# A change to a kernel

A Trainium2 kernel in raw Bass. Each change is traced through the code before it is run; then its result is given, and at the end why.

## The inputs

From the reference program:

~~~python
D_MODEL = 1024
BATCH = 1
SEQ = 256
DEPTH = 2
DEC_BATCH = 8
DEC_SEQ = 16
PAST_LEN = 512
CHUNK = 64
Q_BLOCK = 128
HEAD_DIM = 64
H_SB = 6
H_FOX = 6
H_DSA = 6
MIX_W = 6 * 64
IDX_HEADS = 4
IDX_DIM = 64
TOPK_MAX = 256
N_BRANCH = 3
D_FF = 2816
ROPE_THETA = 10000.0
EPS = 1e-6
FFN_RES = 0.5
N_MOD = 9
N_NORM = 6
SPLIT_SIZES = (3 * MIX_W, 3 * MIX_W, H_FOX, 3 * MIX_W, IDX_HEADS * IDX_DIM, IDX_DIM, IDX_HEADS, N_BRANCH * D_MODEL)
N_IN = 9 * MIX_W + H_FOX + IDX_HEADS * IDX_DIM + IDX_DIM + IDX_HEADS + N_BRANCH * D_MODEL
kernel_name = 'hybrid_streaming_sb_fox_dsa_step'
_drawn_inputs = setup_inputs
def setup_inputs(seed: int = 0) -> dict:
    key = jax.random.key(seed)
    ks = jax.random.split(key, 21)
    def nrm(k, shape):
        return jax.random.normal(k, shape, dtype=jnp.float32)
    kv_sb = (DEPTH, DEC_BATCH, PAST_LEN, H_SB, HEAD_DIM)
    kv_fox = (DEPTH, DEC_BATCH, PAST_LEN, H_FOX, HEAD_DIM)
    kv_dsa = (DEPTH, DEC_BATCH, PAST_LEN, H_DSA, HEAD_DIM)
    return {
        'x_prompt': nrm(ks[0], (BATCH, SEQ, D_MODEL)),
        'x_sample': nrm(ks[1], (DEC_BATCH, DEC_SEQ, D_MODEL)),
        'cache_sb_k': nrm(ks[2], kv_sb),
        'cache_sb_v': nrm(ks[3], kv_sb),
        'cache_fox_k': nrm(ks[4], kv_fox),
        'cache_fox_v': nrm(ks[5], kv_fox),
        'cache_fox_logf': jax.nn.log_sigmoid(1.0 + 0.5 * nrm(ks[6], (DEPTH, DEC_BATCH, PAST_LEN, H_FOX))),
        'cache_dsa_k': nrm(ks[7], kv_dsa),
        'cache_dsa_v': nrm(ks[8], kv_dsa),
        'cache_dsa_kidx': nrm(ks[9], (DEPTH, DEC_BATCH, PAST_LEN, IDX_DIM)),
        'c_prompt': nrm(ks[10], (BATCH, D_MODEL)),
        'c_sample': nrm(ks[11], (DEC_BATCH, D_MODEL)),
        'norm_g': 1.0 + 0.05 * nrm(ks[12], (DEPTH, N_NORM, D_MODEL)),
        'w_ada': nrm(ks[13], (DEPTH, D_MODEL, N_MOD * D_MODEL)) * (0.5 * D_MODEL ** -0.5),
        'b_ada': 0.02 * nrm(ks[14], (DEPTH, N_MOD * D_MODEL)),
        'ffn_w_in': nrm(ks[15], (DEPTH, 2, D_MODEL, 2 * D_FF)) * D_MODEL ** -0.5,
        'ffn_w_out': nrm(ks[16], (DEPTH, 2, D_FF, D_MODEL)) * D_FF ** -0.5,
        'w_in': nrm(ks[17], (DEPTH, D_MODEL, N_IN)) * D_MODEL ** -0.5,
        'b_forget': 1.0 + 0.1 * nrm(ks[18], (DEPTH, H_FOX)),
        'w_branch': nrm(ks[19], (DEPTH, N_BRANCH, MIX_W, D_MODEL)) * MIX_W ** -0.5,
        'w_out': nrm(ks[20], (DEPTH, D_MODEL, D_MODEL)) * D_MODEL ** -0.5,
    }
def setup_inputs(seed=0):
    import zlib
    import numpy as np
    out = dict(_drawn_inputs(seed))
    spreads = {}
    factors = {}
    for name, (base, spread) in spreads.items():
        noise = np.random.default_rng([zlib.crc32(name.encode()), seed]).standard_normal(out[name].shape)
        drawn = base * np.exp(spread * noise) if base else spread * noise
        out[name] = __import__('jax').numpy.asarray(drawn.astype(out[name].dtype))
    for name, factor in factors.items():
        out[name] = (out[name] * factor).astype(out[name].dtype)
    return out
~~~

## The kernel

This version passes the check below. Parts that the changes do not touch are left out, as marked.

~~~python
import concourse.bass as bass
from concourse import mybir
from contextlib import ExitStack, contextmanager
ALU = mybir.AluOpType
ACT = mybir.ActivationFunctionType
AXX = mybir.AxisListType.X
F32 = mybir.dt.float32
P = 128
D = 1024
KD = D // P
NPROMPT = 256
NB = 8
NT = 16
NSAMPLE = NB * NT
T = NPROMPT + NSAMPLE
TT = T // P
DEPTH = 2
PAST = 512
KEYS = PAST + NT
PC = PAST // P
NH = 6
HD = 64
NPAIR = NH // 2
MIX = NH * HD
NBR = 3
SB, FOX, DSA = range(NBR)
# ... lines 27 to 33 left out
TOPK_P = NPROMPT // 4
TOPK_S = KEYS // 4
NEG = -1e30
TAKEN = -3e38
COL_QKV = [0, 3 * MIX, 6 * MIX + NH]
COL_F = 6 * MIX
# ... lines 40 to 47 stand in the diff
U_IN = [N_ADA0, 0]
# ... lines 49 to 55 left out
UNITS = U_OUT[1] + N_OUT
# ... lines 57 to 62 stand in the diff
            return ctx.enter_context(nc.sbuf_tensor(name, [P, width], F32))
        def sem(name):
            return ctx.enter_context(nc.semaphore(name))
        X = sb("X", KD * T)[:, :].rearrange("p (k t) -> p k t", k=KD)
# ... lines 67 to 69 left out
        RING = sb("RING", 2 * 4096)
        QKT = sb("QKT", NBR * 2 * NPAIR * NPROMPT)[:, :].rearrange(
            "p (r i a t) -> p r i a t", r=NBR, i=2, a=NPAIR)
        QBLK = sb("QBLK", NBR * NPAIR * NB * 32)[:, :].rearrange(
            "p (r a b c) -> p r a b c", r=NBR, a=NPAIR, b=NB)
        OTR = sb("OT", NBR * NPAIR * T)
        OT = OTR[:, :].rearrange("p (g t) -> p g t", t=T)
# ... lines 77 to 79 left out
        MASKS = sb("MASKS", 3 * 2 * NPROMPT)[:, :].rearrange("p (r q k) -> p r q k", r=3, q=2)
        IDENT = sb("IDENT", P)
# ... lines 82 to 86 left out
        BSB = sb("BSB", KEYS)
# ... lines 88 to 92 left out
        DMB = sb("DMB", 2 * NPROMPT)[:, :].rearrange("p (q k) -> p q k", q=2)
        QC = sb("QC", 2 * 96)[:, :].rearrange("p (s c) -> p s c", s=2)
        OU = sb("OU", P)
        ST = sb("ST", 64)
# ... lines 97 to 101 left out
        def qr(off, n):
            return QR[:, off:off + n]
# ... lines 104 to 112 left out
        QK = qr(0, NBR * TT * 2 * MIX).rearrange("p (r t c) -> p r t c", r=NBR, t=TT)
        VT = qr(6912, NBR * TT * MIX).rearrange("p (r t c) -> p r t c", r=NBR, t=TT)
        QX = 10368
# ... lines 116 to 121 stand in the diff
        KI2 = OTR[:, o:o + TT * P].rearrange("p (t c) -> p t c", t=TT); o += TT * P
        KIC = OTR[:, o:o + PC * NB * HD].rearrange("p (c w) -> p c w", c=PC); o += PC * NB * HD
# ... lines 124 to 129 left out
        KITP = qr(o, NPROMPT); o += NPROMPT
        assert o <= 6912
# ... lines 132 to 143 stand in the diff
        def by_parity(ap, h, heads, width):
# ... lines 145 to 148 left out
        PS = ctx.enter_context(nc.psum_tensor("PS", [P, 8, 512], F32))
        g_s = nc.dram_tensor("scr_g_sample", (NB * NH, KEYS), F32, kind="Internal").ap()
        g_p = nc.dram_tensor("scr_g_prompt", (NH, NPROMPT), F32, kind="Internal").ap()
        m_s = nc.dram_tensor("scr_mask_sample", (NSAMPLE, KEYS), F32, kind="Internal").ap()
# ... lines 153 to 170 left out
        qk_ready, qk_free = sem("qk_ready"), sem("qk_free")
# ... lines 172 to 176 left out
        msk_ready, msk_stored = sem("msk_ready"), sem("msk_stored")
        s_ready, z_ready, e_ready = sem("ps_ready"), sem("pz_ready"), sem("pe_ready")
        p_done, pt_ready, pt_copied = sem("p_probs_ready"), sem("ppt_ready"), sem("ppt_copied")
        po_ready, po_copied = sem("ppo_ready"), sem("ppo_copied")
        k_full = [sem("k_full0"), sem("k_full1")]
        v_full = [sem("v_full0"), sem("v_full1")]
        k_used, o_ready, o_free = sem("k_used"), sem("o_ready"), sem("o_free")
        pv_ready, ou_ready = sem("pv_ready"), sem("ou_ready")
        kt_ready, kt_free = sem("kt_ready"), sem("kt_free")
# ... lines 186 to 192 stand in the diff
        block = ctx.enter_context(nc.Block())
        def settle(eng):
            eng.sem_inc(settled, 1)
        @contextmanager
        def loop(eng, start, end):
            settle(eng)
            with eng.Fori(start, end) as i:
                yield i
        def chained(eng, chain):
            n = [0]
            def begin():
                settle(eng)
                eng.sem_clear(chain)
                n[0] = 0
            def link(ins):
                n[0] += 1
                ins.then_inc(chain, 1)
                eng.wait_ge(chain, n[0])
            return begin, link
        def sample_cols(ap):
            return ap[:, :, NPROMPT:T].rearrange("p k (b t) -> p k b t", b=NB)
        @contextmanager
# ... lines 215 to 230 stand in the diff
                         t["x_prompt"].rearrange("o (t p) d -> p (o t) d", p=P)).then_inc(in_x, 16)
            sp.dma_start(qr(2048, 1024), t["x_sample"].rearrange("b t d -> (b t) d")).then_inc(in_x, 16)
# ... lines 233 to 235 left out
            sp.dma_start(IDENT[:, :], t["k_ident"]).then_inc(in_k, 16)
            sp.dma_start(ROPE, t["k_rope"]).then_inc(in_k, 16)
            sp.dma_start(BSB[0:96, :], t["k_bsb"]).then_inc(in_k, 16)
# ... lines 239 to 257 left out
            def swiglu_weights(l, f, before, beside=None):
# ... lines 259 to 283 left out
                with loop(sp, 1, 4) as mp:
                    sp.wait_ge(half_used, l * 8 + mp + 4 * f)
# ... lines 286 to 292 stand in the diff
                sp.dma_start(BF[:, :], t["b_forget"][bass.ds(l, 1), :].to_broadcast([P, NH])).then_inc(bf_full, 16)
# ... lines 294 to 337 left out
                sp.dma_start(g_s, GX[0:48, :]).then_inc(g_stored, 16)
                sp.wait_ge(g_ready, l * 2 + 2)
                sp.dma_start(g_p, RSTD[0:NH, 0:NPROMPT]).then_inc(g_stored, 16)
                def gates(g):
# ... lines 342 to 398 stand in the diff
                w = t["w_out"][l].rearrange("(k p) n -> p k n", p=P)
# ... lines 400 to 406 left out
        def _(pe):
# ... lines 408 to 411 left out
            for g in range(6):
                pe.wait_ge(xt_free, g + 1)
                for j in range(4):
                    k, tt = 4 * (g % 2) + j, g // 2
# ... lines 416 to 484 left out
            def swiglu_out(l, f):
                u = U_OUT[f]
                pe.wait_ge(gu_free, l * 44 + (22 * f + 24))
                with loop(pe, 0, 4) as mp:
                    for half in range(2):
                        full(l, u + half, mp)
                        w = ring((u + half) % 2, NFF // 2, 256)
                        for m in range(2):
                            if half == 0:
                                pe.wait_ge(y_free, l * 24 + mp * 2 + (Y_BASE[f] + m + 1))
                            for k in range(NFF // 2):
                                mm = pe.matmul(PS[:, m, 0:T], w[:, k, m * P:(m + 1) * P],
                                               HID[:, half * (NFF // 2) + k, :],
                                               start=(half == 0 and k == 0), stop=(half == 1 and k == NFF // 2 - 1))
                            if half == 1:
# ... lines 500 to 506 stand in the diff
                for a in range(N_ADA0):
# ... lines 508 to 538 left out
                def gate_tile(n, bank):
                    u = U_GATE + n // 3
                    if n % 3 == 0:
                        full(l, u)
                    if n >= 2 and bank < 4:
                        pe.wait_ge(gate_taken, l * 24 + n - 1)
                    w = ring(u % 2, KD, MIX)
                    for k in range(KD):
                        mm = pe.matmul(PS[:, bank, 0:T], w[:, k, (n % 3) * P:(n % 3 + 1) * P], H[:, k, :],
                                       start=(k == 0), stop=(k == KD - 1))
                    mm.then_inc(gate_ready, 1)
                for n in range(GATES[0]):
                    gate_tile(n, n % 2)
                pe.wait_ge(rope_done, l + 1)
# ... lines 553 to 560 stand in the diff
                            mm.then_inc(qk_ready, 1)
# ... lines 562 to 564 left out
                for tt in range(2):
                    pe.wait_ge(it_free, l * 8 + (tt + 1))
                    for a in range(2):
                        pe.transpose(PS[:, 5 + tt, a * P:(a + 1) * P], IDX[:, tt, a * P:(a + 1) * P], IDENT[:, :])
                    pe.transpose(PS[:, 5 + tt, 2 * P:3 * P], KI2[:, tt, :], IDENT[:, :]).then_inc(it_ready, 1)
# ... lines 570 to 574 left out
                pe.transpose(PS[:, 6, 0:P], KI2[:, 2, :], IDENT[:, :]).then_inc(it_ready, 1)
                pe.wait_ge(ki_full, l * 64 + 64)
                for bp in range(4):
                    pe.wait_ge(it_free, l * 8 + (5 + bp))
# ... lines 579 to 585 stand in the diff
# ... lines 586 to 591 left out
                for h in range(IH):
# ... lines 593 to 599 left out
                    if h in (1, 2):
                        pe.wait_ge(relu_ready, l * 6 + 1)
# ... lines 602 to 610 stand in the diff
# ... lines 611 to 618 left out
                for it in range(6):
# ... lines 620 to 637 left out
                    for h in range(NH):
                        for kt in range(2):
                            mm = pe.matmul(PS[64 * (h % 2):64 * (h % 2) + 64, 7, (h // 2) * P:(h // 2 + 1) * P],
                                           VT[:, r, kt, h * HD:(h + 1) * HD],
                                           PTP[:, (h % 2) * NPAIR + h // 2, kt, :],
# ... lines 643 to 699 stand in the diff
# ... lines 700 to 730 left out
        def _(act):
# ... lines 732 to 767 left out
            def take_y(l, i, base):
                for m in range(KD):
                    act.wait_ge(y_ready, l * 24 + (base + m + 1))
# ... lines 771 to 777 stand in the diff
# ... lines 778 to 808 left out
                def take_gate(n, bank):
                    act.wait_ge(gate_ready, l * 24 + (n + 1))
                    A(G[:, n, :], PS[:, bank, 0:T], ACT.Sigmoid).then_inc(gate_taken, 1)
                act.wait_ge(p_free, l * 30 + 33)
                for name, r, src in (("sb_k", SB, QK), ("sb_v", SB, VT), ("fox_k", FOX, QK), ("fox_v", FOX, VT),
# ... lines 814 to 819 left out
                    act.dma_start(t[f"o_{name}_p"][l].rearrange("o (t p) h d -> p (o t) (h d)", p=P),
                                  src[:, r, 0:2, cols]).then_inc(stored, 16)
                    act.dma_start(t[f"o_{name}_s"][l].rearrange("b t h d -> (b t) (h d)"), src[:, r, 2, cols]).then_inc(stored, 16)
                act.dma_start(t["o_dsa_kidx_p"][l].rearrange("o (t p) d -> p (o t) d", p=P), IDX[:, 0:2, IH * HD:IH * HD + HD]).then_inc(kidx_stored, 16)
                act.dma_start(t["o_dsa_kidx_s"][l].rearrange("b t d -> (b t) d"), IDX[:, 2, IH * HD:IH * HD + HD]).then_inc(kidx_stored, 16)
# ... lines 825 to 835 stand in the diff
                                link(A(QBLK[0:64, r, :, :, 0:NT], src[0:64], ACT.Copy))
                                A(QBLK[64:128, r, :, :, NT:2 * NT], src[64:128], ACT.Copy).then_inc(qk_free, 1)
                            n += 1
                act.wait_ge(qip_zero, l + 1)
                for tt in range(2):
                    act.wait_ge(it_ready, l * 8 + (tt + 1))
                    begin()
                    link(A(QIT[:, :, tt * P:(tt + 1) * P], PS[:, 5 + tt, 0:2 * P].rearrange("p (a t) -> p a t", a=2), ACT.Copy))
                    A(KITP[:, tt * P:(tt + 1) * P], PS[:, 5 + tt, 2 * P:3 * P], ACT.Copy).then_inc(it_free, 1)
                act.wait_ge(it_ready, l * 8 + 3)
                begin()
                for par in range(2):
                    s = slice(64 * par, 64 * par + 64)
                    for h in range(IH):
                        dst = QIP[s, h, :].rearrange("p (i c) -> p i c", c=160)[:, :, NT * par:NT * par + NT]
                        src = PS[s, 5, h * P:(h + 1) * P].rearrange("p (i z t) -> p i z t", z=2, t=NT)[:, :, par, :]
# ... lines 852 to 857 left out
                src = PS[:, 6, 0:P].rearrange("p (i z t) -> p i z t", z=2, t=NT)
# ... lines 859 to 863 left out
                for n in range(6):
# ... lines 865 to 869 left out
                    else:
                        A(RL[:, 0:KEYS].rearrange("p (s k) -> p s k", s=2), PS[:, 4 + 2 * (n % 2):6 + 2 * (n % 2), 0:264],
                          ACT.Relu, scale=1 / 16).then_inc(relu_ready, 1)
# ... lines 873 to 880 stand in the diff
                    act.wait_ge(z_ready, l * 6 + (it + 1))
                    if r == SB:
# ... lines 883 to 892 left out
                    for g in range(3):
                        act.wait_ge(pt_ready, l * 18 + (3 * it + g + 1))
                        A(PTP[:, 2 * g:2 * g + 2, :, :], PS[:, 5 + (3 * it + g) % 2, :].rearrange("p (h k q) -> p h k q", h=2, k=2),
                          ACT.Copy).then_inc(pt_copied, 1)
# ... lines 897 to 922 stand in the diff
# ... lines 923 to 927 left out
            for g in range(6):
                act.wait_ge(xt_ready, 6 + g + 1)
                k0, tt = 4 * (g % 2), g // 2
# ... lines 931 to 936 left out
        def _(dve):
            begin, link = chained(dve, vch)
# ... lines 939 to 1038 left out
            def reverse_product(out, factors, zero):
# ... lines 1040 to 1057 stand in the diff
                V.tensor_copy(BG[:, :], PS[:, 7, 0:120]).then_inc(bg_free, 1)
# ... lines 1059 to 1085 left out
                reverse_scan(GX[0:48, 0:KEYS - 1], GS[0:48, 1:KEYS], ZERO[0:48, 1:KEYS], 0).then_inc(g_ready, 1)
                link(V.memset(RSTD[0:NH, NPROMPT - 1:NPROMPT], 0.0))
                reverse_scan(RSTD[0:NH, 0:NPROMPT - 1], VAR[0:NH, 1:NPROMPT], ZERO[0:NH, 1:NPROMPT], 0).then_inc(g_ready, 1)
                dve.wait_ge(g_stored, l * 32 + 32)
                for tt in range(TT):
# ... lines 1091 to 1097 stand in the diff
                    link(V.tensor_copy(QI2[:, :, z * HD:(z + 1) * HD], IDX[:, 2, 0:IH * HD].rearrange("p (h d) -> p h d", h=IH)))
                dve.sem_inc(dup_ready, 1)
                V.memset(QIP, 0.0).then_inc(qip_zero, 1)
                for qt in range(2):
# ... lines 1102 to 1106 left out
                    for h in range(1, IH):
                        ins = V.scalar_tensor_tensor(out=ISC[:, 0:256], in0=by_parity(RL, h, IH, 256), scalar=w[:, h:h + 1],
                                                     in1=ISC[:, 0:256], op0=ALU.mult, op1=ALU.add)
# ... lines 1110 to 1116 stand in the diff
                begin()
# ... lines 1118 to 1131 stand in the diff
                    r, qt = it // 2, it % 2
                    begin()
# ... lines 1134 to 1136 left out
                    for z in range(2):
                        S = PS[:, 2 * z:2 * z + 2, :].rearrange("p b (h k) -> p (b h) k", h=2)[:, 0:NPAIR, :]
                        bias = (MASKS[:, 0, qt, :], None, DMB[:, qt, :])[r]
                        bias = GB[:, z::2, :] if r == FOX else bias[:, None, :].to_broadcast([P, NPAIR, NPROMPT])
# ... lines 1141 to 1144 left out
                    if r == SB:
# ... lines 1146 to 1149 left out
                        V.tensor_tensor(EP[:, :, 0:NPROMPT - 1], EP[:, :, 0:NPROMPT - 1], ZP[:, :, 0:NPROMPT - 1],
                                        ALU.mult).then_inc(p_done, 1)
                        dve.wait_ge(p_done, l * 6 + (it + 1))
                    else:
# ... lines 1154 to 1156 left out
                        link(V.reciprocal(ST[:, 16:16 + NH], ST[:, 8:8 + NH]))
# ... lines 1158 to 1223 stand in the diff
                        dve.wait_ge(br_ready, l * 24 + m * 3 + (n + 1))
                        g = G[:, m + n * KD, :]
                        dst = MG[:, m, :] if n == 0 else MGT
                        V.tensor_tensor(dst, PS[:, n, 0:T], g, ALU.mult).then_inc(br_free, 1)
# ... lines 1228 to 1278 left out
~~~

## The check

Each version is built for the chip and then run in the instruction-level simulator with its race detector on. The run must end, and the outputs must be finite and agree with the reference within bounds. A version can fail by a data race, a semaphore race, a deadlock, NaN or inf, wrong values, a read of memory that it has not written, or a refusal by the build. The simulator fills memory that was never written with NaN and refuses most reads of bytes that still belong to an earlier tile. The race detector takes semaphore waits and drains, with what follows from them, as order. Queue order serves between TensorE's matmuls and transposes, except in the row-tile case below; on another engine it does not order a compute instruction's write after an earlier compute instruction's read, whatever the distance. It also counts as data races, when nothing orders them, two engines on one PSUM bank and 32-partition quadrant, reads included; two matmuls from different row tiles of one tiling mode into one bank and quadrant; and two Pool instructions in which different Q7 cores both read or both write the same 16 partitions, the cores being counted from each operand's start partition. A wait on an engine's compute instruction covers its earlier compute instructions. Most reads of SBUF or PSUM bytes last written under another tensor's name are refused, padding included.

## Change 1, to the kernel above

~~~diff
--- before.py
+++ after.py
@@ -40,8 +40,10 @@
 COL_IDX = 9 * MIX + NH
 NIDX = IH * HD + HD + IH
 COL_GATE = COL_IDX + NIDX
-GATES = [6, 8, 9, 16]
-GATE_AT = [16, 18, 20, 21, 22, 23, 24]
+GATES = [6, 8, 9]
+GATE_AT = [9, 10, 11, 12, 13, 14, 15]
+GATE_STEP = {s: GATE_AT[6] + s for s in range(9)}
+ROUND_STEP = {s: 2 for s in range(8)}
 N_IN, N_OUT, N_PROJ, N_GATE, N_BRANCH, N_WOUT = 11, 8, 10, 8, 4, 2
 N_ADA = 18
 N_ADA0 = 6
@@ -57,6 +59,7 @@
 assert UNITS % 2 == 0
 Y_BASE = [0, 2 * KD, KD]
 NSTEP = NB * NBR
+assert TOPK_P % 8 == 0 and TOPK_S // 8 == 2 * NB
 def program(nc, t):
     with ExitStack() as ctx:
         def sb(name, width):
@@ -116,6 +119,9 @@
         GS, GX, LFC = qr(QX, KEYS), qr(QX + KEYS, KEYS), qr(QX + 2 * KEYS, PC * 48)
         RT = qr(QX, 2304)
         RL, ISC, WK = qr(QX, 1024), qr(QX + 1024, KEYS), qr(QX + 1024 + KEYS, KEYS)
+        KNT = [RING[:, 3072:4096], RING[:, 7168:8192]]
+        KNT = [KNT[r // 2][:, (r % 2) * MIX:(r % 2 + 1) * MIX].rearrange("p (a t) -> p a t", a=NPAIR) for r in range(NBR)]
+        WKS = RING[:, 7168 + MIX:7168 + MIX + KEYS]
         M8 = ST[:, 56:64]
         IDX = OTR[:, 0:TT * NIDX].rearrange("p (t c) -> p t c", t=TT)
         o = TT * NIDX
@@ -132,12 +138,13 @@
         ZP, EP, LP = (qr(i * 1536, 1536).rearrange("p (h k) -> p h k", h=NH) for i in range(3))
         PTP = qr(3 * 1536, 1536).rearrange("p (h k q) -> p h k q", h=NH, k=2)
         GB = qr(QX, 1536).rearrange("p (h k) -> p h k", h=NH)
-        KC = qr(0, 3840).rearrange("p (s c w) -> p s c w", s=2, c=PC + 1)
-        VC = qr(3840, 3840).rearrange("p (s c w) -> p s c w", s=2, c=PC + 1)
-        KT = qr(7680, NPAIR * KEYS).rearrange("p (a k) -> p a k", a=NPAIR)
-        o = 7680 + NPAIR * KEYS
-        ZS, ES0, ES1, LS, BFX, BDX = (qr(o + i * KEYS, KEYS) for i in range(6))
+        KC = qr(0, 3072).rearrange("p (s c w) -> p s c w", s=2, c=PC)
+        VC = qr(3072, 3840).rearrange("p (s c w) -> p s c w", s=2, c=PC + 1)
+        KT = qr(6912, NPAIR * KEYS).rearrange("p (a k) -> p a k", a=NPAIR)
+        o = 6912 + NPAIR * KEYS
+        ZS, ES0, ES1, LS, BX0, BX1 = (qr(o + i * KEYS, KEYS) for i in range(6))
         ES = (ES0, ES1)
+        BX = (BX0, BX1)
         PTS = qr(o + 6 * KEYS, 480).rearrange("p (c q) -> p c q", q=96)
         o += 6 * KEYS + 480
         assert o <= 12960
@@ -186,7 +193,7 @@
         qc_ready, ss_ready, zs_ready, es_ready = sem("qc_ready"), sem("ss_ready"), sem("zs_ready"), sem("es_ready")
         ps_ready = sem("sprobs_ready")
         st_ready, st_copied = sem("st_ready"), sem("st_copied")
-        bfx_full, bdx_full = sem("bfx_full"), sem("bdx_full")
+        bx_full = [sem("bx_full0"), sem("bx_full1")]
         gate_ready, gate_taken = sem("gate_ready"), sem("gate_taken")
         br_ready, br_free, mg_ready = sem("br_ready"), sem("br_free"), sem("mg_ready")
         out_ready, out_stored = sem("out_ready"), sem("out_stored")
@@ -215,16 +222,6 @@
         def by_two(eng, start, end):
             with loop(eng, start // 2, end // 2) as half:
                 yield half * 2
-        def sweep(eng, step):
-            step(0, 0)
-            step(0, 1)
-            with by_two(eng, 0, NB - 2) as b0:
-                for j in range(2, 8):
-                    step(b0, j)
-            for j in range(2, 6):
-                step(NB - 2, j)
-        def has(b0, j):
-            return not isinstance(b0, int) or 0 <= b0 * NBR + j < NSTEP
         @block.sync
         def _(sp):
             sp.dma_start(qr(0, 2048).rearrange("p (t d) -> p t d", t=2),
@@ -286,7 +283,7 @@
                     load(u, ffn_out(l, f, u, mp, 0))
                     sp.wait_ge(y_ready, l * 24 + mp * 2 + Y_BASE[f])
                     load(u + 1, ffn_out(l, f, u + 1, mp, 1))
-            with sp.Fori(0, DEPTH) as l:
+            for l in range(DEPTH):
                 sp.wait_ge(bg_free, l + 1)
                 sp.dma_start(BGR[0:72, :], t["b_ada"][l].rearrange("(m p) -> m p", p=P)).then_inc(bg_full, 16)
                 sp.dma_start(BGR[72:120, :], t["norm_g"][l].rearrange("n (k p) -> (n k) p", p=P)).then_inc(bg_full, 16)
@@ -342,57 +339,62 @@
                     u = U_GATE + g
                     sp.wait_ge(gate_ready, l * 24 + 3 * (g - 1))
                     load(u, by_k(u, w, COL_GATE + g * MIX, MIX))
-                for g in range(2, 7):
+                for g in range(2, 4):
                     gates(g)
                 sp.wait_ge(g_stored, l * 32 + 32)
                 sp.wait_ge(is_done, l + 1)
                 sp.dma_start(GB, g_p.rearrange("(o h) k -> o h k", o=1).to_broadcast([P, NH, NPROMPT])).then_inc(gb_full, 16)
-                sp.wait_ge(msk_ready, l * 3 + 3)
-                sp.dma_start(m_s, WK).then_inc(msk_stored, 16)
-                gates(7)
+                gates(4)
+                gates(5)
                 sp.wait_ge(stored, l * 208 + 208)
                 settle(sp)
                 sp.wait_ge(po_copied, l * 6 + 6)
-                sp.wait_ge(msk_stored, l * 16 + 16)
                 settle(sp)
-                def load_keys(b0, j):
-                    b, r = b0 + j // 3, j % 3
-                    st = l * NSTEP + b0 * 3 + j
+                def load_keys(s):
+                    r, b = divmod(s, NB)
                     ck = t[("cache_sb_k", "cache_fox_k", "cache_dsa_k")[r]]
-                    nk = t[("o_sb_k_s", "o_fox_k_s", "o_dsa_k_s")[r]]
-                    sp.wait_ge(k_used, st + 1)
+                    sp.wait_ge(k_used, l * NSTEP + s + 1)
                     settle(sp)
-                    sp.dma_start(KC[:, j % 2, 0:PC, :],
-                                 ck[l, b].rearrange("(c p) h d -> p c (h d)", p=P)).then_inc(k_full[j % 2], 16)
-                    sp.dma_start(KC[0:NT, j % 2, PC, :], nk[l, b].rearrange("t h d -> t (h d)")).then_inc(k_full[j % 2], 16)
+                    sp.dma_start(KC[:, s % 2, :, :],
+                                 ck[l, b].rearrange("(c p) h d -> p c (h d)", p=P)).then_inc(k_full[s % 2], 16)
                     if r != SB:
-                        sp.wait_ge(zs_ready, st)
+                        sp.wait_ge(zs_ready, l * NSTEP + s + 1)
                         settle(sp)
                     for h in range(NH):
                         if r == FOX:
-                            sp.dma_start(BFX[h * NT:(h + 1) * NT, :],
-                                         g_s[bass.ds(b * NH + h, 1), :].to_broadcast([NT, KEYS])).then_inc(bfx_full, 16)
+                            sp.dma_start(BX[s % 2][h * NT:(h + 1) * NT, :],
+                                         g_s[b * NH + h:b * NH + h + 1, :].to_broadcast([NT, KEYS])).then_inc(bx_full[s % 2], 16)
                         if r == DSA:
-                            sp.dma_start(BDX[h * NT:(h + 1) * NT, :],
-                                         m_s[bass.ds(b * NT, NT), :]).then_inc(bdx_full, 16)
-                def load_step(b0, j):
-                    b, r = b0 + j // 3, j % 3
-                    if has(b0, j + 1):
-                        load_keys(b0, j + 1)
+                            sp.dma_start(BX[s % 2][h * NT:(h + 1) * NT, :],
+                                         m_s[b * NT:(b + 1) * NT, :]).then_inc(bx_full[s % 2], 16)
+                def load_step(s):
+                    r, b = divmod(s, NB)
+                    if s + 1 == 2 * NB:
+                        sp.wait_ge(msk_stored, l * 16 + 16)
+                        settle(sp)
+                    if s + 1 < NSTEP:
+                        load_keys(s + 1)
                     cv = t[("cache_sb_v", "cache_fox_v", "cache_dsa_v")[r]]
                     nv = t[("o_sb_v_s", "o_fox_v_s", "o_dsa_v_s")[r]]
-                    sp.wait_ge(pv_ready, l * NSTEP + b0 * 3 + (j + 1))
+                    sp.wait_ge(pv_ready, l * NSTEP + s + 1)
                     settle(sp)
-                    sp.dma_start(VC[:, j % 2, 0:PC, :],
-                                 cv[l, b].rearrange("(c p) h d -> p c (h d)", p=P)).then_inc(v_full[j % 2], 16)
-                    sp.dma_start(VC[0:NT, j % 2, PC, :], nv[l, b].rearrange("t h d -> t (h d)")).then_inc(v_full[j % 2], 16)
-                load_keys(0, 0)
-                sweep(sp, load_step)
+                    sp.dma_start(VC[:, s % 2, 0:PC, :],
+                                 cv[l, b].rearrange("(c p) h d -> p c (h d)", p=P)).then_inc(v_full[s % 2], 16)
+                    sp.dma_start(VC[0:NT, s % 2, PC, :], nv[l, b].rearrange("t h d -> t (h d)")).then_inc(v_full[s % 2], 16)
+                load_keys(0)
+                for s in range(NSTEP):
+                    load_step(s)
+                    if s in (0, 3):
+                        gates(6 + s // 3)
+                    if s == NB:
+                        sp.wait_ge(msk_ready, l * 3 + 3)
+                        sp.dma_start(m_s, WKS).then_inc(msk_stored, 16)
                 w = t["w_branch"][l].rearrange("n (k p) d -> p (n k) d", p=P)
                 for i in range(N_BRANCH):
                     u = U_BRANCH + i
                     if i < 2:
                         sp.wait_ge(gate_ready, l * 24 + 21 + 3 * i)
+                        sp.wait_ge(msk_stored, l * 16 + 16)
                     else:
                         sp.wait_ge(br_ready, l * 24 + 6 * (i - 1))
                     load(u, by_k(u, w, i * 256, 256, k=9))
@@ -500,7 +502,7 @@
                                 mm.then_inc(y_ready, 1)
                         if half == 0:
                             mm.then_inc(half_used, 1)
-            with pe.Fori(0, DEPTH) as l:
+            for l in range(DEPTH):
                 mean_square(l, 0)
                 pe.wait_ge(bg_full, l * 32 + 32)
                 pe.transpose(PS[:, 7, 0:120], BGR[0:120, :], IDENT[0:120, 0:120]).then_inc(bg_ready, 1)
@@ -553,8 +555,8 @@
                 n = 0
                 for r in range(NBR):
                     for tt in range(TT):
-                        for i in range(2 if tt < 2 else 1):
-                            pe.wait_ge(qk_free, l * 15 + (n + 1))
+                        for i in range(2):
+                            pe.wait_ge(qk_free, l * 18 + (n + 1))
                             for a in range(NPAIR):
                                 mm = pe.transpose(PS[:, 3 + n % 2, a * P:(a + 1) * P],
                                                   QK[:, r, tt, i * MIX + a * P:i * MIX + (a + 1) * P], IDENT[:, :])
@@ -579,7 +581,7 @@
                     for c in range(PC):
                         mm = pe.transpose(PS[:, 5 + bp % 2, c * P:(c + 1) * P], KIC[:, c, bp * P:(bp + 1) * P], IDENT[:, :])
                     mm.then_inc(it_ready, 1)
-                pe.wait_ge(qk_free, l * 15 + 17)
+                pe.wait_ge(qk_free, l * 18 + 20)
                 pe.wait_ge(gate_taken, l * 24 + GATES[0])
                 pe.wait_ge(it_free, l * 8 + 4)
                 for qt in range(2):
@@ -602,9 +604,7 @@
                         for n in range(GATES[h - 1], GATES[h]):
                             gate_tile(n, n % 2)
                 pe.wait_ge(relu_ready, l * 6 + 6)
-                for n in range(GATES[2], GATES[3]):
-                    gate_tile(n, n % 2)
-                pe.wait_ge(gate_taken, l * 24 + GATES[3])
+                pe.wait_ge(gate_taken, l * 24 + GATES[2])
                 def prompt_scores(it):
                     r, qt = it // 2, it % 2
                     if it:
@@ -643,57 +643,65 @@
                                            start=(kt == 0), stop=(kt == 1))
                     mm.then_inc(po_ready, 1)
                 pe.wait_ge(po_copied, l * 6 + 6)
-                def turn(b0, j):
-                    s = j % 2
-                    pe.wait_ge(k_full[s], l * (NSTEP * 16) + b0 * 48 + 32 * (j // 2 + 1))
-                    pe.wait_ge(kt_free, l * NSTEP + b0 * 3 + (j + 1))
+                def turn(s):
+                    pe.wait_ge(k_full[s % 2], l * (NSTEP * 8) + 16 * (s // 2 + 1))
+                    pe.wait_ge(kt_free, l * NSTEP + s + 1)
                     for a in range(NPAIR):
                         for c in range(PC):
-                            pe.transpose(PS[:, a, c * P:(c + 1) * P], KC[:, s, c, a * P:(a + 1) * P], IDENT[:, :])
-                    for a in range(NPAIR):
-                        mm = pe.transpose(PS[:, 3, a * NT:(a + 1) * NT], KC[0:NT, s, PC, a * P:(a + 1) * P], IDENT[0:NT, 0:NT])
+                            mm = pe.transpose(PS[:, a, c * P:(c + 1) * P], KC[:, s % 2, c, a * P:(a + 1) * P], IDENT[:, :])
                     mm.then_inc(kt_ready, 1)
-                def output(b0, j):
-                    pe.wait_ge(ou_ready, l * NSTEP + b0 * 3 + (j + 2))
+                def output(s):
+                    pe.wait_ge(ou_ready, l * NSTEP + s + 2)
                     settle(pe)
                     pe.transpose(PS[:, 7, P:P + 96], OU[0:96, :], IDENT[0:96, 0:96]).then_inc(o_ready, 1)
-                def probs_and_values(b0, j):
-                    st = l * NSTEP + b0 * 3 + j
-                    pe.wait_ge(ps_ready, st + 1)
+                def turn_probs(s):
+                    if s < NB:
+                        pe.wait_ge(ps_ready, l * NB + s + 1)
+                    else:
+                        pe.wait_ge(es_ready, l * NSTEP + s + 1)
+                    pe.wait_ge(st_copied, l * NSTEP + s)
                     for c in range(PC):
-                        pe.transpose(PS[:, 6, c * 96:(c + 1) * 96], ES[j % 2][0:96, c * P:(c + 1) * P], IDENT[0:96, 0:96])
-                    pe.transpose(PS[0:NT, 6, 384:480], ES[j % 2][0:96, PAST:KEYS], IDENT[0:96, 0:96]).then_inc(st_ready, 1)
-                    pe.wait_ge(v_full[j % 2], l * (NSTEP * 16) + b0 * 48 + 32 * (j // 2 + 1))
-                    pe.wait_ge(ou_ready, st + 1)
-                    pe.wait_ge(o_free, st + 1)
-                    pe.wait_ge(st_copied, st + 1)
+                        pe.transpose(PS[:, 6, c * 96:(c + 1) * 96], ES[s % 2][0:96, c * P:(c + 1) * P], IDENT[0:96, 0:96])
+                    pe.transpose(PS[0:NT, 6, 384:480], ES[s % 2][0:96, PAST:KEYS], IDENT[0:96, 0:96]).then_inc(st_ready, 1)
+                def values(s):
+                    pe.wait_ge(v_full[s % 2], l * (NSTEP * 16) + 32 * (s // 2 + 1))
+                    pe.wait_ge(ou_ready, l * NSTEP + s + 1)
+                    pe.wait_ge(o_free, l * NSTEP + s + 1)
+                    pe.wait_ge(st_copied, l * NSTEP + s + 1)
                     for c in range(PC + 1):
                         n = P if c < PC else NT
                         for a in range(NPAIR):
                             mm = pe.matmul(PS[32 * a:32 * a + 32, 7, 0:P], PTS[0:n, c, a * 32:(a + 1) * 32],
-                                           VC[0:n, j % 2, c, a * P:(a + 1) * P], start=(c == 0), stop=(c == PC))
+                                           VC[0:n, s % 2, c, a * P:(a + 1) * P], start=(c == 0), stop=(c == PC))
                     mm.then_inc(pv_ready, 1)
-                def step(b0, j):
-                    st = l * NSTEP + b0 * 3 + j
-                    pe.wait_ge(kt_free, st + 2)
-                    pe.wait_ge(qc_ready, st + 1)
-                    pe.wait_ge(zs_ready, st + 2)
+                def step(s):
+                    pe.wait_ge(kt_free, l * NSTEP + s + 2)
+                    pe.wait_ge(qc_ready, l * NSTEP + s + 1)
+                    pe.wait_ge(zs_ready, l * NSTEP + s + 2)
                     for half in range(2):
                         for a in range(NPAIR):
-                            mm = pe.matmul(PS[32 * a:32 * a + 32, 4 + half, 0:264], QC[:, j % 2, a * 32:(a + 1) * 32],
+                            mm = pe.matmul(PS[32 * a:32 * a + 32, 4 + half, 0:264], QC[:, s % 2, a * 32:(a + 1) * 32],
                                            KT[:, a, half * 264:(half + 1) * 264], start=True, stop=True)
                     mm.then_inc(ss_ready, 1)
-                    if has(b0, j + 1):
-                        turn(b0, j + 1)
-                    if has(b0, j - 2):
-                        output(b0, j - 2)
-                    if has(b0, j - 1):
-                        probs_and_values(b0, j - 1)
-                turn(0, 0)
-                sweep(pe, step)
-                output(NB - 2, 4)
-                probs_and_values(NB - 2, 5)
-                output(NB - 2, 5)
+                    if s + 1 < NSTEP:
+                        turn(s + 1)
+                    if s >= 1:
+                        turn_probs(s - 1)
+                    if s in GATE_STEP:
+                        n = GATE_STEP[s]
+                        pe.wait_ge(gate_taken, l * 24 + n)
+                        gate_tile(n, 3)
+                    if s >= 2:
+                        output(s - 2)
+                    if s >= 1:
+                        values(s - 1)
+                turn(0)
+                for s in range(NSTEP):
+                    step(s)
+                output(NSTEP - 2)
+                turn_probs(NSTEP - 1)
+                values(NSTEP - 1)
+                output(NSTEP - 1)
                 pe.wait_ge(o_free, l * 24 + 24 + 1)
                 for i in range(N_BRANCH):
                     full(l, U_BRANCH + i)
@@ -771,7 +779,7 @@
                     A(SQ[:, m, :], PS[:, m % 2, 0:T], ACT.Square).then_inc(sq_ready, 1)
                     A(Y[:, m, 0:NPROMPT], PS[:, m % 2, 0:NPROMPT], ACT.Identity, scale=MOD[:, (3 * i + 2) * KD + m, 0:1])
                     A(Y[:, m, NPROMPT:T], PS[:, m % 2, NPROMPT:T], ACT.Copy).then_inc(y_free, 1)
-            with act.Fori(0, DEPTH) as l:
+            for l in range(DEPTH):
                 squares_of_x(l, 0)
                 rstd(l, 0)
                 act.wait_ge(coef_ready, l * 2 + 1)
@@ -825,11 +833,13 @@
                 n = 0
                 for r in range(NBR):
                     for tt in range(TT):
-                        for i in range(2 if tt < 2 else 1):
-                            act.wait_ge(qk_ready, l * 15 + (n + 1))
+                        for i in range(2):
+                            act.wait_ge(qk_ready, l * 18 + (n + 1))
                             src = PS[:, 3 + n % 2, 0:MIX].rearrange("p (a t) -> p a t", a=NPAIR)
                             if tt < 2:
                                 A(QKT[:, r, i, :, tt * P:(tt + 1) * P], src, ACT.Copy).then_inc(qk_free, 1)
+                            elif i:
+                                A(KNT[r], src, ACT.Copy).then_inc(qk_free, 1)
                             else:
                                 src = src.rearrange("p a (b t) -> p a b t", b=NB)
                                 begin()
@@ -873,8 +883,6 @@
                     if n in (1, 2):
                         for g in range(GATES[n - 1], GATES[n]):
                             take_gate(g, g % 2)
-                for n in range(GATES[2], GATES[3]):
-                    take_gate(n, n % 2)
                 for it in range(6):
                     r = it // 2
                     begin()
@@ -897,26 +905,31 @@
                     act.wait_ge(po_ready, l * 6 + (it + 1))
                     A(OT[:, 3 * r:3 * r + 3, (it % 2) * P:(it % 2 + 1) * P],
                       PS[:, 7, 0:MIX].rearrange("p (a q) -> p a q", a=NPAIR), ACT.Copy).then_inc(po_copied, 1)
-                def turned_keys(b0, j):
-                    act.wait_ge(kt_ready, l * NSTEP + b0 * 3 + (j + 1))
+                def turned_keys(s):
+                    r, b = divmod(s, NB)
+                    act.wait_ge(kt_ready, l * NSTEP + s + 1)
                     act.sem_inc(k_used, 1)
                     link(A(KT[:, :, 0:PAST], PS[:, 0:NPAIR, :], ACT.Copy))
-                    A(KT[:, :, PAST:KEYS], PS[:, 3, 0:NPAIR * NT].rearrange("p (a t) -> p a t", a=NPAIR), ACT.Copy).then_inc(kt_free, 1)
-                def step(b0, j):
-                    st = l * NSTEP + b0 * 3 + j
-                    e = ES[j % 2]
+                    A(KT[:, :, PAST:KEYS], KNT[r][:, :, b * NT:(b + 1) * NT], ACT.Copy).then_inc(kt_free, 1)
+                def step(s):
+                    e = ES[s % 2]
+                    p = s % 2
                     begin()
-                    if has(b0, j + 1):
-                        turned_keys(b0, j + 1)
-                    act.wait_ge(zs_ready, st + 3)
-                    if j % 3 == SB:
+                    if s + 1 < NSTEP:
+                        turned_keys(s + 1)
+                    act.wait_ge(zs_ready, l * NSTEP + s + 3)
+                    if s < NB:
                         link(A(LS[0:96, :], ZS[0:96, :], ACT.Sigmoid, scale=-1.0))
                         A(e[0:96, :], ZS[0:96, :], ACT.Sigmoid).then_inc(es_ready, 1)
                     else:
-                        A(e[0:96, :], ZS[0:96, :], ACT.Exp, bias=ST[0:96, 0:1], accum_out=ST[0:96, 8:9]).then_inc(es_ready, 1)
-                begin()
-                turned_keys(0, 0)
-                sweep(act, step)
+                        A(e[0:96, :], ZS[0:96, :], ACT.Exp, bias=ST[0:96, p:p + 1],
+                          accum_out=ST[0:96, 8 + p:9 + p]).then_inc(es_ready, 1)
+                    if s in GATE_STEP:
+                        take_gate(GATE_STEP[s], 3)
+                begin()
+                turned_keys(0)
+                for s in range(NSTEP):
+                    step(s)
                 take_y(l, 1, Y_BASE[2])
                 rstd(l, 3)
                 squares_of_x(l, 2)
@@ -1040,18 +1053,12 @@
                 return V.tensor_tensor_scan(out[:, ::-1], factors[:, ::-1], zero[:, ::-1], 1.0, ALU.mult, ALU.add)
             def reverse_scan(out, terms, more, n):
                 return V.tensor_tensor_scan(out[:, ::-1], terms[:, ::-1], more[:, ::-1], 0.0, ALU.add, ALU.add)
-            def choose(keys, rounds, rest):
+            def choose(keys, rounds):
                 w = WK[:, 0:keys]
-                with loop(dve, 0, rounds) as _:
-                    begin()
+                for _ in range(rounds):
                     link(V.max(M8, w))
                     link(V.match_replace(w, M8, w, TAKEN))
-                begin()
-                if rest:
-                    link(V.max(M8, w))
-                    link(V.memset(M8[:, rest:8], TAKEN))
-                    link(V.match_replace(w, M8, w, TAKEN))
-            with dve.Fori(0, DEPTH) as l:
+            for l in range(DEPTH):
                 sums(l, 0)
                 begin()
                 dve.wait_ge(bg_ready, l + 1)
@@ -1091,7 +1098,7 @@
                     rotate(QK[:, DSA, tt, :], 2 * NH, tt)
                     rotate(IDX[:, tt, 0:5 * HD], 5, tt)
                 dve.sem_inc(rope_done, 1)
-                dve.wait_ge(qk_free, l * 15 + 17)
+                dve.wait_ge(qk_free, l * 18 + 20)
                 dve.wait_ge(stored, l * 208 + 208)
                 for z in range(2):
                     link(V.tensor_copy(KI2[:, :, z * HD:(z + 1) * HD], IDX[:, :, IH * HD:(IH + 1) * HD]))
@@ -1110,7 +1117,7 @@
                         link(ins)
                     dve.sem_inc(relu_free, 1)
                     link(V.tensor_tensor(WK[:, 0:256], ISC[:, 0:256], MASKS[:, 2, qt, :], ALU.add))
-                    choose(NPROMPT, TOPK_P // 8, TOPK_P % 8)
+                    choose(NPROMPT, TOPK_P // 8)
                     V.tensor_scalar(DMB[:, qt, :], WK[:, 0:256], TAKEN / 2, NEG, ALU.is_gt, ALU.mult).then_inc(msk_ready, 1)
                     dve.wait_ge(msk_ready, l * 3 + (qt + 1))
                 w = IDX[:, 2, (IH + 1) * HD:]
@@ -1118,14 +1125,11 @@
                 for h in range(IH):
                     dve.wait_ge(relu_ready, l * 6 + (3 + h))
                     if h == 0:
-                        link(V.tensor_scalar(WK, RL[:, 0:KEYS], w[:, 0:1], None, ALU.mult))
+                        link(V.tensor_scalar(WKS, RL[:, 0:KEYS], w[:, 0:1], None, ALU.mult))
                     else:
-                        link(V.scalar_tensor_tensor(out=WK, in0=RL[:, 0:KEYS], scalar=w[:, h:h + 1], in1=WK,
+                        link(V.scalar_tensor_tensor(out=WKS, in0=RL[:, 0:KEYS], scalar=w[:, h:h + 1], in1=WKS,
                                                     op0=ALU.mult, op1=ALU.add))
                     dve.sem_inc(relu_free, 1)
-                choose(KEYS, TOPK_S // 8, TOPK_S % 8)
-                V.tensor_scalar(WK, WK, TAKEN / 2, NEG, ALU.is_gt, ALU.mult).then_inc(msk_ready, 1)
-                dve.wait_ge(msk_ready, l * 3 + 3)
                 dve.wait_ge(kidx_stored, l * 32 + 32)
                 dve.sem_inc(is_done, 1)
                 for it in range(6):
@@ -1158,66 +1162,82 @@
                         V.tensor_tensor(EP, EP, ST[:, 16:16 + NH][..., None].to_broadcast([P, NH, NPROMPT]), ALU.mult).then_inc(p_done, 1)
                         dve.wait_ge(p_done, l * 6 + (it + 1))
                 dve.wait_ge(po_copied, l * 6 + 6)
-                dve.wait_ge(gate_taken, l * 24 + 24)
-                def output(b0, j):
-                    b, r = b0 + j // 3, j % 3
-                    dve.wait_ge(o_ready, l * NSTEP + b0 * 3 + (j + 1))
+                def output(s):
+                    r, b = divmod(s, NB)
+                    dve.wait_ge(o_ready, l * NSTEP + s + 1)
                     src = PS[:, 7, P:P + 96].rearrange("p (a c) -> p a c", a=NPAIR)
-                    o = OT[:, 3 * r:3 * r + 3, bass.ds(b * NT + NPROMPT, NT)]
+                    o = OT[:, 3 * r:3 * r + 3, b * NT + NPROMPT:(b + 1) * NT + NPROMPT]
                     V.tensor_copy(o[0:64], src[0:64, :, 0:NT])
                     V.tensor_copy(o[64:128], src[64:128, :, NT:2 * NT]).then_inc(o_free, 1)
-                def turned_probs(b0, j):
-                    dve.wait_ge(st_ready, l * NSTEP + b0 * 3 + (j + 1))
+                def turned_probs(s):
+                    dve.wait_ge(st_ready, l * NSTEP + s + 1)
                     V.tensor_copy(PTS[:, 0:PC, :], PS[:, 6, 0:384].rearrange("p (c q) -> p c q", q=96))
                     V.tensor_copy(PTS[0:NT, PC, :], PS[0:NT, 6, 384:480]).then_inc(st_copied, 1)
-                def output_rows(b0, j):
-                    dve.wait_ge(pv_ready, l * NSTEP + b0 * 3 + (j + 3))
-                    V.tensor_copy(OU[0:96, :], PS[0:96, 7, 0:P]).then_inc(ou_ready, 1)
-                def queries(b0, j):
-                    b, r = b0 + j // 3, j % 3
-                    V.tensor_copy(QC[:, j % 2, :].rearrange("p (a c) -> p a c", a=NPAIR), QBLK[:, r, :, b, :]).then_inc(qc_ready, 1)
-                def step(b0, j):
-                    b, r = b0 + j // 3, j % 3
-                    st = l * NSTEP + b0 * 3 + j
-                    e = ES[j % 2]
+                def output_rows(s):
+                    p = s % 2
+                    dve.wait_ge(pv_ready, l * NSTEP + s + 3)
+                    if s < NB:
+                        V.tensor_copy(OU[0:96, :], PS[0:96, 7, 0:P]).then_inc(ou_ready, 1)
+                    else:
+                        link(V.reciprocal(ST[0:96, 16 + p:17 + p], ST[0:96, 8 + p:9 + p]))
+                        V.tensor_scalar(OU[0:96, :], PS[0:96, 7, 0:P], ST[0:96, 16 + p:17 + p], None, ALU.mult).then_inc(ou_ready, 1)
+                def queries(s):
+                    r, b = divmod(s, NB)
+                    V.tensor_copy(QC[:, s % 2, :].rearrange("p (a c) -> p a c", a=NPAIR), QBLK[:, r, :, b, :]).then_inc(qc_ready, 1)
+                def choose_some(first, n):
+                    for i in range(first, first + n):
+                        link(V.max(M8, WKS))
+                        if i == TOPK_S // 8:
+                            link(V.memset(M8[:, TOPK_S % 8:8], TAKEN))
+                        link(V.match_replace(WKS, M8, WKS, TAKEN))
+                def step(s):
+                    r = s // NB
+                    e = ES[s % 2]
+                    p = s % 2
                     begin()
-                    dve.wait_ge(ss_ready, st + 1)
-                    if r == FOX:
-                        dve.wait_ge(bfx_full, l * (NB * 96) + b * 96 + 96)
-                    if r == DSA:
-                        dve.wait_ge(bdx_full, l * (NB * 96) + b * 96 + 96)
-                    bias = (BSB, BFX, BDX)[r][0:96, :].rearrange("p (s k) -> p s k", s=2)
+                    dve.wait_ge(ss_ready, l * NSTEP + s + 1)
+                    if r != SB:
+                        dve.wait_ge(bx_full[s % 2], l * (NB * 96) + ((s - NB) // 2 + 1) * 96)
+                    bias = (BSB if r == SB else BX[s % 2])[0:96, :].rearrange("p (s k) -> p s k", s=2)
                     link(V.scalar_tensor_tensor(out=ZS[0:96, :].rearrange("p (s k) -> p s k", s=2), in0=PS[0:96, 4:6, 0:264],
                                                 scalar=SCALE, in1=bias, op0=ALU.mult, op1=ALU.add))
                     if r == FOX:
                         link(V.tensor_tensor(ZS[0:96, PAST:KEYS], ZS[0:96, PAST:KEYS], MFOX[0:96, :], ALU.add))
                     if r != SB:
-                        link(V.tensor_reduce(ST[0:96, 0:1], ZS[0:96, :], AXX, ALU.max, negate=True))
+                        link(V.tensor_reduce(ST[0:96, p:p + 1], ZS[0:96, :], AXX, ALU.max, negate=True))
                     dve.sem_inc(zs_ready, 1)
-                    if has(b0, j + 1):
-                        queries(b0, j + 1)
-                    if has(b0, j - 2):
-                        output(b0, j - 2)
-                    if has(b0, j - 1):
-                        turned_probs(b0, j - 1)
-                    dve.wait_ge(es_ready, st + 1)
+                    if s + 1 < NSTEP:
+                        queries(s + 1)
+                    if s >= 1:
+                        turned_probs(s - 1)
                     if r == SB:
+                        dve.wait_ge(es_ready, l * NSTEP + s + 1)
                         link(reverse_product(ZS[0:96, 0:KEYS - 1], LS[0:96, 1:KEYS], ZERO[0:96, 1:KEYS]))
                         V.tensor_tensor(e[0:96, 0:KEYS - 1], e[0:96, 0:KEYS - 1], ZS[0:96, 0:KEYS - 1], ALU.mult).then_inc(ps_ready, 1)
+                    if s in ROUND_STEP:
+                        choose_some(2 * s, ROUND_STEP[s])
+                    if s == NB:
+                        choose_some(2 * NB, 1)
+                        V.tensor_scalar(WKS, WKS, TAKEN / 2, NEG, ALU.is_gt, ALU.mult).then_inc(msk_ready, 1)
+                    if s >= 2:
+                        output(s - 2)
+                    if s >= 1:
+                        output_rows(s - 1)
+                    if r == SB:
+                        dve.wait_ge(ps_ready, l * NB + s + 1)
                     else:
-                        link(V.reciprocal(ST[0:96, 16:17], ST[0:96, 8:9]))
-                        V.tensor_scalar(e[0:96, :], e[0:96, :], ST[0:96, 16:17], None, ALU.mult).then_inc(ps_ready, 1)
-                    if has(b0, j - 1):
-                        output_rows(b0, j - 1)
-                    dve.wait_ge(ps_ready, st + 1)
-                begin()
-                queries(0, 0)
-                sweep(dve, step)
-                output(NB - 2, 4)
-                turned_probs(NB - 2, 5)
-                output_rows(NB - 2, 5)
-                output(NB - 2, 5)
+                        dve.wait_ge(es_ready, l * NSTEP + s + 1)
+                begin()
+                queries(0)
+                for s in range(NSTEP):
+                    step(s)
+                begin()
+                output(NSTEP - 2)
+                turned_probs(NSTEP - 1)
+                output_rows(NSTEP - 1)
+                output(NSTEP - 1)
                 dve.wait_ge(o_free, l * 24 + 25)
+                dve.wait_ge(gate_taken, l * 24 + 24)
                 with loop(dve, 0, KD) as m:
                     begin()
                     for n in range(NBR):
~~~

### Trace

1. The hunks in order.
 - Constants: `GATES` ends at 9, `GATE_AT` is 9..15, `GATE_STEP` maps s=0..8 to gates 15..23, `ROUND_STEP` gives two rounds for s=0..7.
 - Buffers: `KNT` and `WKS` are in `RING`; `KC` loses its fifth chunk; `KT`, `ZS`, `ES`, `LS`, `PTS` move; `BX0/BX1` replace `BFX/BDX`, with `bx_full[2]`.
 - `sweep` and `has` go; the printed depth loops and the sample loop become Python loops, branch-major (`r, b = divmod(s, NB)`).
 - SP: gate loads 6 and 7 and the mask store move into the sample steps.
 - PE: 18 QK transposes; bank 3 carries gates instead of new-key transposes; `turn_probs` and `values` are split.
 - ACT: copies `KNT`; takes gates in steps; exp uses `ST` columns by parity.
 - DVE: `WKS` selection spreads over steps 0..8; normalisation moves to `OU`; the `gate_taken` wait moves.

2. Space. `KC` is 0..3072, `VC` 3072..6912, `KT` 6912..8496, six rows of 528 end at 11664, and `PTS` ends at 12144, below 12960. In `RING`, `KNT` takes 3072..3840 and 7168..7552, and `WKS` takes 7552..8080. A gate unit is 8*384 = 3072 words (0..3072 or 4096..7168); a branch unit is 9*256 = 2304. No load after the QK transposes touches these bytes until the output weights. Those come once the branch phase has begun, where PE has waited for `o_free` 25, which follows the last ACT read of `KNT`. Could the mask store still be reading? SP passed `msk_stored` at s=15. Both overlaps close.

3. QK transposes. There are 3*3*2 = 18, with banks `3 + n % 2`. Old total 15 had final wait 17, so `qk_free` starts at 2; 18 gives 20, as both final waits say. With i=1 and tt=2 the source is the third tile's K, and `KNT[r]` holds [pair, token]. `KNT[r][:, :, b * NT:(b + 1) * NT]` is sample b's keys. All three writes signal `qk_free`, PE waits 20 and later gives `kt_ready`, on which ACT waits before reading: the same-engine read is ordered and the bytes are written.

4. Gates. Before the prompt 0..8 are made, one per prompt iteration makes 9..14, and steps 0..8 make 15..23: 24 in all. `gates(6)` waits for 15, which frees the slot used by 12..14; gate 18 needs it at step 3, and SP loads it after s=0. `gates(7)` waits for 18, met at PE step 2, and serves gate 21 at step 6. Gates 4 and 5 wait 9 and 12, met by the end of the prompt. At step s, `gate_taken` n requires ACT step s-1 to be done; for s=0 it requires 15 gates by the end of the prompt. Bank 3 is no longer written by `turn`, so there is no collision. The prompt gates' bank lines are left out; the last iteration still has one gate, as before. Whether `H` shares bytes with something is also left out; no printed sample write names it.

5. Key loads. `k_full[s % 2]` gains 16 twelve times per layer, 192 = 24*8; s=0 waits 16, s=13 waits 112, s=23 waits 192. `k_used` s+1 with initial 2 means that step s-2 was turned. `v_full` gains 384 = 24*16 per layer.

6. Bias. Step s leaves `zs_ready` at s+3, since ACT waits that. Loading BX for s waits s+1, so step s-2 has read that buffer. Each parity has 8 loads of 96, 768 = NB*96: s=8 waits 96, s=15 waits 384, s=23 waits 768. The six DMAs of s+2 cannot fill the count early, because they follow step s's `zs_ready`. The mask load at s=16 follows `msk_stored`.

7. Could SP's `msk_ready` wait at s=8 deadlock? DVE step 8 needs BX for 8 (issued in `load_step(7)`) and `st_ready` for 7. PE gives that after `turn(9)`, whose keys SP issues at the head of `load_step(8)`. The V wait there needs `values(6)` in PE step 7. Everything is issued before SP blocks, so no cycle exists.

8. Selection. TOPK_S is 132, so 16 full rounds and one of 4. Steps 0..7 run i = 0..15; step 8 runs i=16, where `M8[:, 4:8]` is set to `TAKEN`. Each instruction is linked. `M8` is `ST[56:64]`, apart from columns 0,1,8,9,16,17. TOPK_P is 64, eight full rounds, so losing `rest` is harmless. The unrolled `link` count continues consistently without `begin`.

9. Probabilities. For s<8 PE waits `ps_ready` l*8+s+1, eight per layer; for the rest `es_ready`. ES parity reuse: ACT at s waits for DVE step s, and DVE step s-1 waited `st_ready` of s-2, so PE has read it. ZS reuse: SB waits `ps_ready` at the end of the step, the others `es_ready`. LS is read under a link before the next `zs_ready`.

10. Bank 6: `turn_probs(s)` waits `st_copied` s, the copy of s-1. PTS: `values(s-2)` precedes `turn_probs(s-1)` on PE, and DVE waits on the latter. Bank 7: `values(s-1)` waits `o_free` s, which with initial 1 is `output(s-2)`; `output(s-2)` waits `ou_ready` s, which is its own rows copied; DVE's rows copy waits `pv_ready`. These three waits, with DVE's wait for `o_ready` in its `output`, separate PE and DVE there.

11. Late normalisation. ACT's sum in `ST[8 + p]` is read in DVE step s+1, after `es_ready` at the end of step s. ACT rewrites it at s+2, after `zs_ready` of that step. `ST[16 + p]` is read by the `OU` write; its next write is at DVE step s+3, after `o_ready` of s, which followed `ou_ready`. Rows are h*16+t, so one scalar per row is the same algebra. VectorE takes one PSUM input, which is legal by the Trainium skill's PSUM page.

12. Tail. `output(22)`, `turn_probs(23)`, `values(23)` and `output(23)` match DVE's order, and `gate_taken` 24 is waited before G is read.

13. The riskiest new access is ACT's read of `KNT` in the weight ring while gate loads run; the 3072-word gate width and the `qk_free` 20 to `kt_ready` chain close it. The remaining risk is in left-out lines, such as the prompt gates' banks and the extent of `H`. The forecast is a pass.

Verdict before the run: it passes the check (chance of passing: 83 in 100).

### Result

The version passed the check. It also gave the right result on a Trainium2 chip.

## Why change 1 passed

A near version deadlocked:

~~~text
DeadlockException: Deadlock detected!
simulate(): machine quiescent with 5 timeline(s) still parked — deadlock:
  Core 0: ACT waits for PE, PE waits for DVE, DVE waits for ACT.
  The program has branches, so an instruction said to be still to come may never run.
  Core 0: ACT is stuck at I-6076 (EventSemaphore, just before kernel.py:911): kt_ready (Sem187) is 1 and must be >= 2. PE I-3322 (Matmult, kernel.py:650) adds 1 on each pass of its loop, and PE is stuck in that loop at I-9888; 23 more instructions would add to it.
[cut]
~~~

From that version to this one (the hunks that bear on the fault; 4 others are left out):

~~~diff
--- before.py
+++ after.py
@@ -346,4 +346,5 @@
                 sp.dma_start(GB, g_p.rearrange("(o h) k -> o h k", o=1).to_broadcast([P, NH, NPROMPT])).then_inc(gb_full, 16)
                 gates(4)
+                gates(5)
                 sp.wait_ge(stored, l * 208 + 208)
                 settle(sp)
@@ -384,6 +385,6 @@
                 for s in range(NSTEP):
                     load_step(s)
-                    if s in GATE_STEP and GATE_STEP[s] % 3 == 0 and GATE_STEP[s] // 3 + 1 < N_GATE and s:
-                        gates(GATE_STEP[s] // 3 + 1)
+                    if s in (0, 3):
+                        gates(6 + s // 3)
                     if s == NB:
                         sp.wait_ge(msk_ready, l * 3 + 3)
@@ -1162,5 +1163,4 @@
                         dve.wait_ge(p_done, l * 6 + (it + 1))
                 dve.wait_ge(po_copied, l * 6 + 6)
-                dve.wait_ge(gate_taken, l * 24 + 24)
                 def output(s):
                     r, b = divmod(s, NB)
@@ -1238,4 +1238,5 @@
                 output(NSTEP - 1)
                 dve.wait_ge(o_free, l * 24 + 25)
+                dve.wait_ge(gate_taken, l * 24 + 24)
                 with loop(dve, 0, KD) as m:
                     begin()
~~~

The place most likely to break is the gate handshake, because gates 15 to 23 now run inside the sample steps. DVE must not ask for all 24 before it has run those steps. Here `dve.wait_ge(gate_taken, l * 24 + 24)` stands after `output(NSTEP - 1)` and before the first printed read of `G`.

The near version had that wait before `queries(0)`. ACT can supply only 15 increments before the steps. DVE then never signals `qc_ready`. PE has run `turn(0)`, so `kt_ready` is 1, and stops in `step(0)` before `turn(1)`, likely on `qc_ready`. ACT stops in `turned_keys(1)` needing 2, ahead of its `take_gate`. That is the printed ring: ACT waits for PE, PE for DVE, DVE for ACT.

A second fault stood behind it. The near version's SP condition gives only `gates(7)` (s=3), with units 5 and 6 never loaded. PE would likely have starved at gate 15 (not run). This version loads 5, then 6 after s=0 and 7 after s=3.

The deciding rule is the code's own: a wait may not need increments whose producers need the waiting engine's later work. The message confirms it.

The trace in hindsight. The forecast was right. Step 4 decided it, with step 12 placing the 24 wait: nine gates 15..23 in steps 0..8, loads 6 and 7 waiting for 15 and 18. Recounted, the totals 20, 192, 384 and 768, the space end 12144 and the 16 full rounds plus 4 hold. Step 12 gives the moved wait only a clause and does not ask what happens if it stays early. Step 2 rests on left-out lines for the width and timing of the output-weight load; step 4 does for the prompt gates' banks and for `H`. The pass settles those doubts in the simulator, and the chip run gave the right result.

To carry over. When producers of a counted semaphore move into a later phase, compare each wait's target with what can be produced before it, on every engine in that phase. Also list which weight units are loaded against which are used.
